# A change to a kernel

A Trainium2 kernel in raw Bass. Each change is traced through the code before it is run; then its result is given, and at the end why.

## The inputs

From the reference program:

~~~python
D_MODEL = 1024
BATCH = 1
SEQ = 1024
DEPTH = 1
N_MIXERS = 3
PLE_DIM = 256
EPS = 1e-6
ATTN_HEADS = 16
ATTN_KV_HEADS = 4
ATTN_HEAD_DIM = 64
WINDOW = 128
ATTN_BLOCK = 128
CONV_WIDTH = 31
SSM_EXPAND = 2
SSM_D_INNER = SSM_EXPAND * D_MODEL
SSM_HEAD_DIM = 64
SSM_HEADS = SSM_D_INNER // SSM_HEAD_DIM
SSM_GROUPS = 8
SSM_STATE = 128
SSM_CONV = 4
SSM_CHUNK = 128
MLP_HIDDEN = 4 * D_MODEL
kernel_name = "hybrid_swa_conformer_ssd_trunk"
~~~

The reference program's inputs, by name, type and shape:

~~~text
x: float32 [1, 1024, 1024]
p: float32 [1, 1, 1024, 256]
mix_norm_g: float32 [1, 1024]
mlp_norm_g: float32 [1, 1024]
ple_norm_g: float32 [1, 1024]
a_wqkv: float32 [1, 1024, 1536]
a_q_norm_g: float32 [1, 64]
a_k_norm_g: float32 [1, 64]
a_sinks: float32 [1, 16]
a_wo: float32 [1, 1024, 1024]
b_w_pw1: float32 [0, 1024, 2048]
b_b_pw1: float32 [0, 2048]
b_w_dw: float32 [0, 31, 1024]
b_b_dw: float32 [0, 1024]
b_ln_g: float32 [0, 1024]
b_ln_b: float32 [0, 1024]
b_w_pw2: float32 [0, 1024, 1024]
b_b_pw2: float32 [0, 1024]
c_w_in: float32 [0, 1024, 6176]
c_w_conv: float32 [0, 4, 4096]
c_b_conv: float32 [0, 4096]
c_dt_bias: float32 [0, 32]
c_A_log: float32 [0, 32]
c_D: float32 [0, 32]
c_norm_g: float32 [0, 2048]
c_w_out: float32 [0, 2048, 1024]
m_w1: float32 [1, 1024, 4096]
m_w2: float32 [1, 4096, 1024]
ple_w_proj: float32 [1, 256, 1024]
ple_w_gate: float32 [1, 1024, 1024]
~~~

## The kernel

This version passes the check below. Parts that the changes do not touch are left out, as marked.

~~~python
from contextlib import ExitStack
import concourse.bass as bass
from concourse import mybir
F32 = mybir.dt.float32
F32R = mybir.dt.float32r
U32 = mybir.dt.uint32
ALU = mybir.AluOpType
ACT = mybir.ActivationFunctionType
AX = mybir.AxisListType
P = 128
BANK = 512
EPS = 1e-6
WARM_UP = 26
HI, LO = 0, 1
PASSES = ((HI, HI), (HI, LO), (LO, HI))
# ... lines 16 to 30 left out
def trunk_layer(nc, x, x_turned, p_turned, head_cols, mlp_g, ple_g, wqkv, sinks, wo, w1, w2, w_proj, w_gate, out):
    T, D = x.shape
    H = sinks.shape[0]
    HD = wo.shape[0] // H
    QKV = wqkv.shape[1]
    KV = (QKV // HD - H) // 2
    G = H // KV
# ... lines 38 to 44 left out
    assert (KT, NB, G, KV, HD, NG, PT, NC) == (8, 8, 4, 4, 64, 8, 2, 2)
# ... lines 46 to 53 left out
    with ExitStack() as ctx:
        def sem(name):
            return ctx.enter_context(nc.semaphore(name))
        def sb(name, shape, dt, where=ctx):
            return where.enter_context(nc.sbuf_tensor(name, shape, dt))
# ... lines 59 to 86 left out
        nmax = sb("nmax", [P, 2, G], F32)
        rmax = sb("rmax", [P, 2, G], F32)
        denom = sb("denom", [P, 2, G], F32)
        rden = sb("rden", [P, 2, G], F32)
# ... lines 91 to 98 left out
        qT = sb("qT", [P, H, P], F32R, in_a)
        kT = sb("kT", [P, 2, KV, 2, P], F32R, in_a)
# ... lines 101 to 105 left out
        probs = sb("probs", [P, 2, G, P + 2], F32, in_a)
# ... lines 107 to 131 left out
        xT_of = ((xT[:, HI], xT[:, LO]), (xT1_hi[:], xT1_lo[:]))
# ... lines 133 to 186 left out
        pair = [ctx.enter_context(nc.psum_tensor(f"pair{i}", [P, 2, BANK], F32)) for i in range(4)]
        ps = [pair[i // 2][:, i % 2, :] for i in range(8)]
# ... lines 189 to 194 left out
        tsum = [WA_f[:, j, LO] for j in range(4)]
# ... lines 196 to 218 left out
        def summed_by(g, i):
            return 4 * (g - 1) + i
        def copied_by(g, name):
            order = ("z11", "z12", "z22") if g == 1 else ("z11", "z22", "z12")
            return 3 * (g - 1) + order.index(name) + 1
        def joined_after(q):
            g, i = group_of(q)
            if g == 1 and i in (1, 3):
                return ("z12", 1) if i == 1 else (None, 0)
            return {3: ("z12", 1), 4: ("z22", 2), 5: ("z11", 3), 6: ("z21", 4)}.get(i, (None, 0))
        raw2 = [wo_raw[:, k, :] for k in RAW2_WB]
        raw2 += [emb[:].rearrange("p b n -> p (b n)")[:, 0:D], emb[:].rearrange("p b n -> p (b n)")[:, D:2 * D],
                 act_buf[:].rearrange("p a n -> p (a n)")]
        R2 = len(raw2)
        def landed(n):
            return 16 * (n // R2 + 1) + (16 if n % R2 < len(RAW2_WB) else 0)
        def row_kept(b):
            return 16 * (3 if b < 2 else 2)
        units = []
        unit_of = {}
        for t in range(STEPS):
            for what in range(2 if PRODUCTS[t // NG][2] is None else 3):
                unit_of[t, what] = len(units)
                units.append((t, what))
        sums_of = [t for t in range(STEPS) if PRODUCTS[t // NG][2] is not None]
        def joined(t):
            return sums_of.index(t) + 1
        def operand(t, which, s):
            k0, n0 = ((0, 1), (0, 0), (1, 1), (1, 0))[t % 4]
            return uT[:, s, 4 * k0 + 2 * which:4 * k0 + 2 * which + 2, n0 * BANK:(n0 + 1) * BANK]
        def unit(t, what):
            return raw2[unit_of[t, what] % R2].rearrange("p (k n) -> p k n", k=2)
        posts = [(j, m, i) for j in range(len(PRODUCTS)) for m in range(4) for i in range(len(PRODUCTS[j][4]))]
        def post_tile(n):
            j, m, i = posts[n]
            r, c, op = PRODUCTS[j][4][i]
            return 4 * r + m, c, op
        def posted_by(b):
            return max(n for n in range(len(posts)) if post_tile(n)[0] == b) + 1
        def posts_until(j):
            return sum(1 for x in posts if x[0] <= j)
        pv_bank = ps[7]
        def proj_bank(X, b, par):
            if X == "q8" and isinstance(b, int) and b == 0:
# ... lines 263 to 269 stand in the diff
        x_in = sem("x_in")
        row_moved = [sem(f"row_moved{i}") for i in range(8)]
        ring_in = [sem(f"ring_in{i}") for i in range(2)]
        emb_in = sem("emb_in")
        out_done = sem("out_done")
        ident_ready = sem("ident_ready")
        half_ready = sem("half_ready")
        zeros_ready = sem("zeros_ready")
        dist_step = sem("dist_step")
        current_ready = sem("current_ready")
        bias_first = sem("bias_first")
        bias_full = sem("bias_full")
        w_hi = sem("w_hi")
        w_split = sem("w_split")
        wb_in = [sem(f"wb_in{k}") for k in range(KT)]
        wo_hi = sem("wo_hi")
        wo_lo = sem("wo_lo")
        x_squared = sem("x_squared")
        x_var = sem("x_var")
        x_rstd = sem("x_rstd")
        x_eps = sem("x_eps")
        columns_in = sem("columns_in")
        gq_ready = sem("gq_ready")
        xt_first = sem("xt_first")
        xt_in = sem("xt_in")
        x_scaled = sem("x_scaled")
        xT_hi = sem("xT_hi")
        xT_ready = sem("xT_ready")
        projected = {X: sem(f"{X}_projected") for X in PARTS}
        squared = {X: sem(f"{X}_squared") for X in PARTS}
        summed = {X: sem(f"{X}_summed") for X in PARTS}
        var_ready = {X: sem(f"{X}_var_ready") for X in PARTS}
        rstd_ready = {X: sem(f"{X}_rstd_ready") for X in PARTS}
        normed = {X: sem(f"{X}_normed") for X in PARTS}
        turned = {X: sem(f"{X}_turned") for X in PARTS}
        T_hi = {X: sem(f"{X}_T_hi") for X in PARTS}
        T_ready = {X: sem(f"{X}_T_ready") for X in PARTS}
        k_shifted = sem("k_shifted")
        v_staged = sem("v_staged")
        v_diffed = sem("v_diffed")
        dv_moved = sem("dv_moved")
        v_hi = sem("v_hi")
        v_ready = sem("v_ready")
        scores_ready = sem("scores_ready")
        wrapped = sem("wrapped")
# ... lines 315 to 379 left out
        def stand(eng, s, value):
            eng.wait_ge(s, value)
            if not isinstance(value, int):
                eng.sem_inc(passed, 1)
        def wait(eng, s, value):
            if not isinstance(value, int) or value > 0:
                eng.wait_ge(s, value)
# ... lines 387 to 402 left out
        def q_rows(odd, s):
            return slice(HD, P) if odd != (s == LO) else slice(0, HD)
        def q_heads(X, odd):
            at = 0 if X == "q0" else H // 2
            return slice(at + odd, at + H // 2, 2)
        def out_bank(b, odd, c):
            return ps[6] if isinstance(b, int) and (b, c) == (1, 0) else ps[2 * odd + c]
        last_pieces = ((7, slice(0, BANK // 2)), (6, slice(BANK // 2, BANK)))
# ... lines 411 to 414 left out
        def b_banks(odd):
            return (ps[6], ps[7]) if odd else (ps[4], ps[5])
# ... lines 417 to 419 left out
        def _(sp):
# ... lines 421 to 579 left out
            for s in range(NB * NC):
                c, b = piece_of(s)
                for i, (_, cols) in enumerate(last_pieces if s == NB * NC - 1 else ((0, slice(0, BANK)),)):
                    sp.wait_ge(out_ready, s + 1 + i)
                    there = slice(c * BANK + cols.start, c * BANK + cols.stop)
# ... lines 585 to 587 left out
        def _(pool):
# ... lines 589 to 594 left out
            def row_norm(squares, var_sem, rstd_sem, b):
                stand(pool, squares, b + 1)
# ... lines 597 to 599 left out
            def x_norm(b):
                stand(pool, x_squared, b + 1)
                pool.tensor_scalar(row_var[:], row_ssq[:], 1.0 / D, EPS, ALU.mult, ALU.add).then_inc(x_var, 1)
                pool.wait_ge(x_var, b + 1)
                pool.tensor_tensor(row_rstd[:], row_var[:], half[:, 0:1], ALU.pow).then_inc(x_rstd, 1)
                pool.tensor_scalar(row_eps[:], row_var[:], EPS, 1.0, ALU.mult, ALU.mult).then_inc(x_eps, 1)
                stand(pool, x_eps, b + 1)
            def scale_x(b):
                pool.wait_ge(xt_in, 16 * b + 16)
                pool.wait_ge(columns_in, 16)
                pool.tensor_tensor(xt[:], xt[:], mix_col.unsqueeze(2).to_broadcast([P, KT, P]),
                                   ALU.mult).then_inc(x_scaled, 1)
            def head_norm(X, b):
                stand(pool, summed[X], b + 1)
                pool.tensor_scalar(var[X][:], ssq[X][:], 1.0 / HD, row_eps[:], ALU.mult, ALU.add).then_inc(var_ready[X], 1)
                pool.wait_ge(var_ready[X], b + 1)
                pool.tensor_tensor(rstd[X][:], var[X][:], half[:, 0:NH[X]], ALU.pow).then_inc(rstd_ready[X], 1)
            pool.memset(kT[:].bitcast(F32), 0.0).then_inc(zeros_ready, 1)
            pool.memset(vprev[:], 0.0).then_inc(zeros_ready, 1)
            pool.memset(current[:], 1.0).then_inc(current_ready, 1)
            pool.wait_ge(current_ready, 1)
            pool.affine_select(out=current[:], in_=current[:], compare_op=ALU.is_ge, fill=0.0,
                               base=0, pattern=[[-1, P]], channel_multiplier=1).then_inc(current_ready, 1)
            pool.iota(dist[:], pattern=[[-1, 2 * P]], base=P, channel_multiplier=1,
                      allow_small_or_imprecise_dtypes=True).then_inc(dist_step, 1)
            pool.wait_ge(dist_step, 1)
            pool.affine_select(out=dist[:], in_=dist[:], compare_op=ALU.is_ge, fill=0.0,
                               base=P, pattern=[[-1, 2 * P]], channel_multiplier=1).then_inc(dist_step, 1)
            pool.wait_ge(dist_step, 2)
            pool.affine_select(out=dist[:], in_=dist[:], compare_op=ALU.is_ge, fill=0.0,
                               base=-1, pattern=[[1, 2 * P]], channel_multiplier=-1).then_inc(dist_step, 1)
            pool.wait_ge(dist_step, 3)
            pool.tensor_tensor(dist[:, 0:P], dist[:, 0:P], dist[:, P:2 * P], ALU.add).then_inc(dist_step, 1)
            pool.wait_ge(dist_step, 4)
            pool.affine_select(out=dist[:, P:2 * P], in_=dist[:, P:2 * P], compare_op=ALU.is_ge, fill=-1e3 * MASKED,
                               base=0, pattern=[[-1, P]], channel_multiplier=1).then_inc(dist_step, 1)
            pool.wait_ge(dist_step, 5)
            def bias_of(h, cols, ready):
                slope = 2.0 ** (-8.0 * (h + 1) / H)
                pool.tensor_scalar(bias[:, h, :], dist[:, cols], -slope, 1.0, ALU.mult, ALU.mult).then_inc(ready, 1)
            for h in range(H):
                if h == 11:
                    scale_x(1)
                    x_norm(0)
                    head_norm("k", 0)
                if h == 14:
                    head_norm("q0", 0)
                bias_of(h, slice(P, 2 * P), bias_first)
            def copy(to, what):
                return pool.tensor_scalar(to, what.bitcast(F32), 1.0, 1.0, ALU.mult, ALU.mult)
            def shift_k(b):
                stand(pool, scores_ready, 8 * b)
                copy(kT[:, :, :, 0, :].rearrange("p s v n -> p (s v) n"),
                     kT[:, :, :, 1, :].rearrange("p s v n -> p (s v) n")).then_inc(k_shifted, 1)
            def dv_hi_part(b):
                stand(pool, v_diffed, b + 1)
                if not (isinstance(b, int) and b == 0):
                    stand(pool, pv_done, 4 * b)
                copy(vz[:, 0, HI, :], vprev[:]).then_inc(dv_moved, 1)
            def keep_v(b):
                stand(pool, v_ready, 2 * b + 2)
                copy(vprev[:], vnext[:]).then_inc(dv_moved, 1)
            def mask_probs(t):
                stand(pool, pT_hi, t + 1)
                pool.affine_select(out=pT[:, HI, 0, :], in_=pT[:, HI, 1, :].bitcast(F32), compare_op=ALU.is_gt, fill=0.0,
                                   base=0, pattern=[[0, G], [-1, P]], channel_multiplier=1).then_inc(pT_masked, 1)
                stand(pool, pT_ready, t + 1)
                pool.affine_select(out=pT[:, LO, 0, :], in_=pT[:, LO, 1, :].bitcast(F32), compare_op=ALU.is_gt, fill=0.0,
                                   base=0, pattern=[[0, G], [-1, P]], channel_multiplier=1).then_inc(pT_masked, 1)
            def place_sinks(n, j):
                t, i = 4 * n + j, j % 2
                if not isinstance(t, int) or t >= 2:
                    stand(pool, exps_done, t - 1)
                pool.tensor_scalar(probs[:, i, :, P], sink[:, G * j:G * j + G], 1.0, 1.0, ALU.mult,
                                   ALU.mult).then_inc(sink_placed, 1)
            def body(n, last=False):
                head_norm("q8", n)
                place_sinks(n, 1)
                mask_probs(4 * n - 1)
                if not last:
                    x_norm(n + 1)
                    if not (isinstance(n, int) and n == NB - 2):
                        scale_x(n + 2)
                place_sinks(n, 2)
                dv_hi_part(n)
                mask_probs(4 * n)
                if not last:
                    head_norm("q0", n + 1)
                    keep_v(n)
                place_sinks(n, 3)
                if not last:
                    head_norm("k", n + 1)
                mask_probs(4 * n + 1)
                if not last:
                    shift_k(n + 1)
                    place_sinks(n + 1, 0)
                mask_probs(4 * n + 2)
            pool.wait_ge(consts_in, 16)
            place_sinks(0, 0)
            place_sinks(0, 1)
            head_norm("q8", 0)
            for j in range(GROUPS):
                if j == 3:
                    shift_k(1)
                pool.wait_ge(biased, G * (j + 1))
                for r in range(G):
                    bias_of(G * j + r, slice(0, P), bias_full)
# ... lines 707 to 732 left out
        def _(act):
            def hi_unit(u, kind, k, free=()):
                for s, v in free:
                    wait(act, s, v)
# ... lines 737 to 742 left out
                dst = split_to(kind, k, HI)
                nc.scalar.activation(dst, shaped(raw, dst), ACT.Copy).then_inc(w_hi, 1)
# ... lines 745 to 748 left out
            def x_squares(b):
                act.wait_ge(x_in, 16 * (b + 1))
                wait(act, x_rstd, b)
                nc.scalar.activation(xn[:], xb[:], ACT.Square, accum_out=row_ssq[:]).then_inc(x_squared, 1)
            def xT_hi_part(b, par):
                act.wait_ge(x_scaled, b + 2)
                if not (isinstance(b, int) and b == 1):
                    act.wait_ge(projected["q8"], b - 1)
                nc.scalar.activation(xT_of[par][HI], xt[:], ACT.Copy).then_inc(xT_hi, 1)
            def first_xT_hi(hf):
                act.wait_ge(x_scaled, hf + 1)
                nc.scalar.activation(xT[:, HI, 4 * hf:4 * hf + 4, :], xt[:, 4 * hf:4 * hf + 4, :],
                                     ACT.Copy).then_inc(xT_hi, 1)
            def part_squares(X, b, par):
                act.wait_ge(projected[X], b + 1)
                if isinstance(b, int) and b == 0:
                    if X == "q0":
                        act.wait_ge(turned["k"], 1)
                    if X == "q8":
                        act.wait_ge(summed["q0"], 1)
                elif X == "q0":
                    act.wait_ge(summed["q8"], b)
                elif X == "k":
                    act.wait_ge(summed["q0"], b + 1)
                else:
                    act.wait_ge(turned["k"], b + 1)
                cols = NH[X] * HD
                nc.scalar.activation(kn[:, 0:cols], proj_bank(X, b, par)[:, 0:cols], ACT.Square).then_inc(squared[X], 1)
            def stage_v(b, par):
                act.wait_ge(projected["k"], b + 1)
                wait(act, v_ready, 2 * b)
                wait(act, dv_moved, 2 * b)
                act.wait_ge(x_rstd, b + 1)
                nc.scalar.activation(vnext[:], proj_bank("k", b, par)[:, KV * HD:2 * KV * HD], ACT.Copy,
                                     scale=row_rstd[:]).then_inc(v_staged, 1)
            def v_hi_part(b):
                act.wait_ge(v_staged, b + 1)
                wait(act, pv_done, 4 * b)
                nc.scalar.activation(vz[:, 1, HI, :], vnext[:], ACT.Copy).then_inc(v_hi, 1)
            def k_hi_part(b, par):
                act.wait_ge(turned["k"], b + 1)
                if isinstance(b, int) and b == 0:
                    act.wait_ge(zeros_ready, 1)
                wait(act, k_shifted, b)
                nc.scalar.activation(kT[:, HI, :, 1, :], proj_bank("k", b, par)[:].rearrange("p (a n) -> p a n", a=KV),
                                     ACT.Copy, scale=gk_col).then_inc(T_hi["k"], 1)
            def q_hi_part(X, b, odd):
                act.wait_ge(turned[X], b + 1)
                wait(act, scores_ready, 8 * b + (-4 if X == "q0" else 0))
                rows = q_rows(odd, HI)
                nc.scalar.activation(qT[rows, q_heads(X, odd), :], turn_bank[rows, :].rearrange("p (a n) -> p a n", a=G),
                                     ACT.Copy, scale=gq_s[rows, :]).then_inc(T_hi[X], 1)
            def exps(n, j):
                t, i = 4 * n + j, j % 2
                act.wait_ge(nmax_ready, t + 1)
                act.wait_ge(sink_placed, t + 1)
                for r in range(G):
                    row = probs[:, i, r, 0:P + 1]
                    ex = nc.scalar.activation(row, row, ACT.Exp, bias=nmax[:, i, r:r + 1],
                                              accum_out=denom[:, i, r:r + 1])
                ex.then_inc(exps_done, 1)
            def pT_hi_part(t, odd):
                act.wait_ge(probs_turned, t + 1)
                wait(act, pv_done, t)
                nc.scalar.activation(pT[:, HI, 1, :], pT_bank[odd][:], ACT.Copy).then_inc(pT_hi, 1)
            def attention_out(n, j):
                t = 4 * n + j
                act.wait_ge(w_split, U_W1)
                act.wait_ge(pv_done, t + 1)
                mine = slice(HD * (j % 2), HD * (j % 2 + 1))
                flat = RES[:].rearrange("p b n -> p (b n)")
                for odd in range(2):
                    moved = nc.scalar.activation(flat[odd * HD:(odd + 1) * HD, bass.ds(n * D + j * 2 * P, 2 * P)],
                                                 pv_bank[mine, odd * 2 * P:(odd + 1) * 2 * P], ACT.Copy)
                moved.then_inc(attended, 1)
            def before(n, j, lag):
                return (n, j - lag) if j >= lag else (n - 1, j - lag + GROUPS)
            def last_part(n, j):
                t = 4 * n + j
                if j == 0:
                    wo_hi_unit(1)
                    exps(n, j)
                    pT_hi_part(t - 1, (j - 1) % 2)
                    attention_out(n - 1, 2)
                    q_hi_part("q8", n, 0)
                    q_hi_part("q8", n, 1)
                    wo_hi_unit(2)
                    wo_hi_unit(3)
                    return
                if j == 2:
                    oT_hi_half(1, 0)
                pT_hi_part(t - 1, (j - 1) % 2)
                attention_out(*before(n, j, 2))
                if j == 1:
                    v_hi_part(n)
# ... lines 844 to 937 left out
            def h_squares(b, summed_sem, base, bb):
                act.wait_ge(attended, NB * GROUPS)
                wait(act, uT_done, 2 * bb)
                stand(act, summed_sem, base + 2 * b + 2)
# ... lines 942 to 950 left out
            def step(b, odd, last=False):
# ... lines 952 to 954 left out
                uT_hi_part(b - 2, b - 2, b_banks(odd))
# ... lines 956 to 994 left out
            def take(q):
# ... lines 996 to 999 left out
                y, z = pair[2 if g % 2 == 1 else 3], pair[0]
# ... lines 1001 to 1095 left out
            def gate(q):
# ... lines 1097 to 1102 left out
                if c in (0, 3):
                    wait(act, out_ready, q - 1)
# ... lines 1105 to 1202 left out
        def _(dve):
            def lo_unit(u, kind, k):
                raw = ring[:, k % 2, :]
                dst, top = split_to(kind, k, LO), split_to(kind, k, HI)
# ... lines 1207 to 1209 left out
                nc.vector.tensor_tensor(dst, shaped(raw, dst), top.bitcast(F32), ALU.subtract).then_inc(w_split, 1)
            def xT_lo_part(b, par):
                dve.wait_ge(xT_hi, b + 2)
                nc.vector.tensor_tensor(xT_of[par][LO], xt[:], xT_of[par][HI].bitcast(F32),
# ... lines 1214 to 1219 left out
            def first_xT_lo(hf):
                dve.wait_ge(xT_hi, hf + 1)
                nc.vector.tensor_tensor(xT[:, LO, 4 * hf:4 * hf + 4, :], xt[:, 4 * hf:4 * hf + 4, :],
# ... lines 1223 to 1229 left out
            def head_scale(X, b, par):
                dve.wait_ge(rstd_ready[X], b + 1)
                if X == "k":
                    dve.wait_ge(v_staged, b + 1)
                cols = NH[X] * HD
                if X != "k":
                    wait(dve, turned[X], b)
                    nc.vector.tensor_tensor(
                        heads[X].rearrange("p (h d) -> p h d", d=HD),
                        proj_bank(X, b, par)[:, 0:cols].rearrange("p (h d) -> p h d", d=HD),
                        rstd[X][:].unsqueeze(2).to_broadcast([P, NH[X], HD]), ALU.mult).then_inc(normed[X], 1)
                    return
                nc.vector.tensor_tensor(
                    heads[X].rearrange("p (h a d) -> p h a d", a=2, d=HD),
                    proj_bank(X, b, par)[:, 0:cols].rearrange("p (h d) -> p h d", d=HD).unsqueeze(2)
                    .to_broadcast([P, NH[X], 2, HD]),
                    rstd[X][:].unsqueeze(2).unsqueeze(3).to_broadcast([P, NH[X], 2, HD]), ALU.mult
                ).then_inc(normed[X], 1)
            def k_lo_part(b, par):
                dve.wait_ge(T_hi["k"], b + 1)
                nc.vector.scalar_tensor_tensor(
                    out=kT[:, LO, :, 1, :], in0=proj_bank("k", b, par)[:].rearrange("p (a n) -> p a n", a=KV),
                    scalar=gk_col, in1=kT[:, HI, :, 1, :].bitcast(F32), op0=ALU.mult,
                    op1=ALU.subtract).then_inc(T_ready["k"], 1)
            def q_lo_part(X, b, odd):
                high, low = q_rows(odd, HI), q_rows(odd, LO)
                dve.wait_ge(T_hi[X], 2 * b + (1 + odd))
                nc.vector.scalar_tensor_tensor(
                    out=qT[low, q_heads(X, odd), :], in0=turn_bank[high, :].rearrange("p (a n) -> p a n", a=G),
                    scalar=gq_s[high, :], in1=qT[high, q_heads(X, odd), :].bitcast(F32), op0=ALU.mult,
                    op1=ALU.subtract).then_inc(T_ready[X], 1)
            def v_diff(b):
                dve.wait_ge(v_staged, b + 1)
                if isinstance(b, int) and b == 0:
                    dve.wait_ge(zeros_ready, 2)
                wait(dve, dv_moved, 2 * b)
                nc.vector.tensor_tensor(vprev[:], vprev[:], vnext[:], ALU.subtract).then_inc(v_diffed, 1)
            def v_lo_part(b):
                dve.wait_ge(v_hi, b + 1)
                nc.vector.tensor_tensor(vz[:, 1, LO, :], vnext[:], vz[:, 1, HI, :].bitcast(F32),
                                        ALU.subtract).then_inc(v_ready, 1)
                dve.wait_ge(dv_moved, 2 * b + 1)
                nc.vector.tensor_tensor(vz[:, 0, LO, :], vprev[:], vz[:, 0, HI, :].bitcast(F32),
                                        ALU.subtract).then_inc(v_ready, 1)
            def add_bias(n, j, first):
                t, i = 4 * n + j, j % 2
# ... lines 1276 to 1285 stand in the diff
                            dve.wait_ge(bias_first, G * (j + 1))
                        else:
                            dve.wait_ge(bias_full, G * (j + 1))
                        wait(dve, probs_turned, t - 1)
# ... lines 1290 to 1296 stand in the diff
                                               in1=nsink[:, G * j:G * j + G], op0=ALU.mult,
                                               op1=ALU.min).then_inc(nmax_ready, 1)
            def invert(n, j):
                t, i = 4 * n + j, j % 2
                dve.wait_ge(exps_done, t + 1)
                nc.vector.reciprocal(rden[:, i, :], denom[:, i, :]).then_inc(rden_ready, 1)
            def scale_probs(n, j):
                t, i = 4 * n + j, j % 2
                dve.wait_ge(rden_ready, t + 1)
                nc.vector.tensor_tensor(probs[:, i, :, 0:P], probs[:, i, :, 0:P],
                                        rden[:, i, :].unsqueeze(2).to_broadcast([P, G, P]),
                                        ALU.mult).then_inc(probs_ready, 1)
            def pT_lo_part(t, odd):
                dve.wait_ge(pT_hi, t + 1)
                nc.vector.tensor_tensor(pT[:, LO, 1, :], pT_bank[odd][:], pT[:, HI, 1, :].bitcast(F32),
                                        ALU.subtract).then_inc(pT_ready, 1)
            def last_part(n, j):
                t = 4 * n + j
                if j == 0:
                    add_bias(n, j, False)
                    wo_lo_unit(1)
                    head_scale("q8", n, 1)
                    pT_lo_part(t - 1, (j - 1) % 2)
                    v_diff(n)
                if j == 1:
                    q_lo_part("q8", n, 0)
                    q_lo_part("q8", n, 1)
                    add_bias(n, j, False)
                    pT_lo_part(t - 1, (j - 1) % 2)
                    v_lo_part(n)
                    wo_lo_unit(2)
                    wo_lo_unit(3)
                if j == 2:
                    add_bias(n, j, False)
                    oT_lo_half(1, 0)
                    pT_lo_part(t - 1, (j - 1) % 2)
                    wo_lo_unit(4)
                if j == 3:
                    add_bias(n, j, False)
                    pT_lo_part(t - 1, (j - 1) % 2)
                    wo_lo_unit(5)
                invert(n, j)
                scale_probs(n, j)
                if j == 3:
# ... lines 1341 to 1386 left out
            def wo_lo_unit(k):
                dve.wait_ge(wo_hi, k + 1)
                nc.vector.tensor_tensor(wo_s[:, LO, k, :], wo_raw[:, k, :], wo_s[:, HI, k, :].bitcast(F32),
                                        ALU.subtract).then_inc(wo_lo, 1)
            def oT_lo_half(b, hf):
                dve.wait_ge(oT_hi, 2 * b + (hf + 1))
                nc.vector.tensor_tensor(oT[:, hf, LO, :], flat[:, bass.ds(b * D + hf * BANK, BANK)],
# ... lines 1394 to 1431 left out
            def add_attention(b, odd):
# ... lines 1433 to 1435 left out
                for c in range(NC):
                    nc.vector.tensor_tensor(flat[:, bass.ds(b * D + c * BANK, BANK)], out_bank(b, odd, c)[:],
# ... lines 1438 to 1443 left out
            def uT_lo_part(b, bb, banks):
                for hf in range(2):
                    dve.wait_ge(uT_hi, 2 * bb + (hf + 1))
                    nc.vector.tensor_tensor(uT[:, LO, 4 * hf:4 * hf + 4, bass.ds(b * P, P)],
# ... lines 1448 to 1450 left out
            def step(b, odd, last=False):
# ... lines 1452 to 1454 left out
                add_attention(b, odd)
                uT_lo_part(b - 2, b - 2, b_banks(odd))
# ... lines 1457 to 1480 left out
            def t1_second():
                dve.wait_ge(t_step, 1)
                nc.vector.tensor_tensor(tsum[T1], tsum[T1], u(LO, 0, 1), ALU.add).then_inc(t_step, 1)
            def t1_third():
                dve.wait_ge(t_step, 2)
                nc.vector.tensor_tensor(tsum[T1], tsum[T1], u(LO, 0, 0), ALU.subtract).then_inc(t_sum, 1)
# ... lines 1487 to 1489 left out
            def t2_second():
                dve.wait_ge(t_step, 3)
                nc.vector.tensor_tensor(tsum[T2], tsum[T2], u(LO, 1, 1), ALU.add).then_inc(t_sum, 1)
# ... lines 1493 to 1495 left out
            def t3_second():
                dve.wait_ge(t_step, 5)
                nc.vector.tensor_tensor(tsum[T3], tsum[T3], u(LO, 0, 0), ALU.subtract).then_inc(t_sum, 1)
# ... lines 1499 to 1501 left out
            def t4_second():
                dve.wait_ge(t_step, 5)
                nc.vector.tensor_tensor(tsum[T4], tsum[T4], u(LO, 1, 0), ALU.add).then_inc(t_sum, 1)
            def t_lo_part(j):
                dve.wait_ge(t_hi, j + 1)
                nc.vector.tensor_tensor(t_s[:, j, LO], tsum[j], t_s[:, j, HI].bitcast(F32),
                                        ALU.subtract).then_inc(t_ready, 1)
            def a_sum_part(g, i):
                if i not in (1, 2, 3, 4):
                    return
                dst = a_source(g, i)
                if i == 1:
                    dve.wait_ge(w1_in[g % 2], 32 * ((g + 1) // 2))
                    add = nc.vector.tensor_tensor(dst, w1_quadrant(g, 0, 1), w1_quadrant(g, 1, 1), ALU.add)
                if i == 2:
                    dve.wait_ge(a_sum, summed_by(g, 1))
                    add = nc.vector.tensor_tensor(dst, a_source(g, 1), w1_quadrant(g, 0, 0), ALU.subtract)
                if i == 3:
                    dve.wait_ge(a_sum, summed_by(g, 2))
                    add = nc.vector.tensor_tensor(dst, w1_quadrant(g, 1, 0), a_source(g, 2), ALU.subtract)
                if i == 4:
                    if g == 1:
                        dve.wait_ge(z_ready, 8)
                    add = nc.vector.tensor_tensor(dst, w1_quadrant(g, 0, 0), w1_quadrant(g, 0, 1), ALU.subtract)
# ... lines 1526 to 1534 left out
            def a_lo_part(q):
                g, i = group_of(q)
                dve.wait_ge(a_hi, q + 1)
                nc.vector.tensor_tensor(a_slot[q % 4][:, LO], a_source(g, i), a_slot[q % 4][:, HI].bitcast(F32),
                                        ALU.subtract).then_inc(a_ready, 1)
            def join_chains(q):
# ... lines 1541 to 1545 left out
                y, z, x = pair[2 if g % 2 == 1 else 3], pair[0], pair[1]
# ... lines 1547 to 1553 left out
                if g == 1 and name == "z12":
                    nc.vector.tensor_tensor(buf, pair[3][:], buf, ALU.add).then_inc(z12_part, 1)
# ... lines 1556 to 1591 left out
            def op_lo_part(t):
                for which in range(2):
                    dve.wait_ge(op_hi, 2 * t + which + 1)
                    nc.vector.tensor_tensor(operand(t, which, LO), unit(t, which), operand(t, which, HI).bitcast(F32),
# ... lines 1596 to 1664 left out
            def post(n):
# ... lines 1666 to 1672 left out
                cols = slice(c * BANK, (c + 1) * BANK)
                bank = ps[4 * (posts[n][0] % 2) + posts[n][1]]
                nc.vector.tensor_tensor(RES[:, b, cols], RES[:, b, cols], bank[:], op).then_inc(posted, 1)
            def uT_lo_part_d(i):
                for hf in range(2):
                    dve.wait_ge(uT_hi, 2 * (NB + i) + (hf + 1))
                    there = u_late[:, :, 4 * hf:4 * hf + 4, i * P:(i + 1) * P]
                    nc.vector.tensor_tensor(there[:, LO], d_banks(i)[hf][:].rearrange("p (k n) -> p k n", k=4),
# ... lines 1681 to 1715 left out
            def add_gated(s):
                c, b = piece_of(s)
                cols = slice(c * BANK, (c + 1) * BANK)
                dve.wait_ge(sig_ready, s + 1)
                if s == NB * NC - 1:
                    for i, (at, half_cols) in enumerate(last_pieces):
# ... lines 1722 to 1725 left out
                        res_cols = slice(c * BANK + half_cols.start, c * BANK + half_cols.stop)
# ... lines 1727 to 1740 left out
            def form(name):
# ... lines 1742 to 1757 left out
                x, y, op = {"T1": lambda: (b12, b11, ALU.subtract), "T2": lambda: (b22, gate_raw["T1"], ALU.subtract),
# ... lines 1759 to 1761 left out
                            "S3": lambda: (there, part("A11", LO), ALU.add),
                            "S2": lambda: (gate_raw["A22"], gate_raw["S3"], ALU.subtract),
                            "S4_first": lambda: (part("A12", HI), there, ALU.subtract),
                            "S4": lambda: (there, part("A12", LO), ALU.add)}[name]()
                nc.vector.tensor_tensor(there, x, y, op).then_inc(gate_sum, 1)
            def gate_lo_part(name):
# ... lines 1768 to 1770 left out
                nc.vector.tensor_tensor(gate_operand(name, LO), gate_raw[name], gate_operand(name, HI).bitcast(F32),
# ... lines 1772 to 1781 left out
            def eT_lo_part(k):
                dve.wait_ge(eT_hi, k + 1)
                nc.vector.tensor_tensor(eT[:, LO, k, :], emb_row(k), eT[:, HI, k, :].bitcast(F32),
# ... lines 1785 to 1835 left out
        def _(pe):
            def project_first(X, *parts):
                w, at = {"k": (wq_kv, 0), "q0": (wq_q, 0), "q8": (wq_q, BANK)}[X]
                for m, unit_k in parts:
# ... lines 1840 to 1842 left out
                    if m == HI:
                        pe.wait_ge(w_hi, u + 1)
                    else:
                        pe.wait_ge(w_split, u + 1)
                    for kt in (2 * unit_k, 2 * unit_k + 1):
                        for s in (HI, LO) if m == HI else (HI,):
                            mm = nc.tensor.matmul(proj_bank(X, 0, 0)[:], xT[:, s, kt, :], w[:, m, kt, at:at + BANK],
                                                  start=(m == HI and kt == 0 and s == HI), stop=(m == LO and kt == KT - 1))
                if parts[-1] == (LO, KT // 2 - 1):
                    mm.then_inc(projected[X], 1)
            def project(X, b, par, kts=range(KT)):
                if kts[0] == 0:
                    pe.wait_ge(xT_ready, b + 2)
                    if X == "q0":
                        pe.wait_ge(T_ready["k"], b)
                    if X == "k":
                        pe.wait_ge(normed["q8"], b)
                    if X == "q8":
                        pe.wait_ge(normed["q0"], b + 1)
                w, at = {"k": (wq_kv, 0), "q0": (wq_q, 0), "q8": (wq_q, BANK)}[X]
                for kt in kts:
                    for i, (s, m) in enumerate(PASSES):
                        mm = nc.tensor.matmul(proj_bank(X, b, par)[:], xT_of[par][s][:, kt, :], w[:, m, kt, at:at + BANK],
                                              start=(kt == 0 and i == 0), stop=(kt == KT - 1 and i == 2))
                if kts[-1] == KT - 1:
                    mm.then_inc(projected[X], 1)
            def turn_k(b, par):
                pe.wait_ge(normed["k"], b + 1)
                for v in range(KV):
                    mm = nc.tensor.transpose(proj_bank("k", b, par)[:, v * P:(v + 1) * P], kn[:, v * P:(v + 1) * P], ident[:])
                mm.then_inc(turned["k"], 1)
            def turn_q(X, b):
                pe.wait_ge(normed[X], b + 1)
                if X == "q8":
                    pe.wait_ge(T_ready["q0"], 2 * b + 2)
                else:
                    wait(pe, T_ready["q8"], 2 * b)
                for a in range(4):
                    mm = nc.tensor.transpose(turn_bank[:, a * P:(a + 1) * P],
                                             heads[X][:, a * P:(a + 1) * P], ident[:])
                mm.then_inc(turned[X], 1)
            def scores(n, j):
                t = 4 * n + j
# ... lines 1886 to 1898 stand in the diff
                wait(pe, pT_ready, t - 1)
                for r in range(G):
                    mm = nc.tensor.transpose(pT_bank[j % 2][:, pos(r) * P:(pos(r) + 1) * P],
                                             probs[:, j % 2, r, 0:P], ident[:])
                mm.then_inc(probs_turned, 1)
            def weigh_values(n, j):
                t = 4 * n + j
                pe.wait_ge(pT_ready, t + 1)
                pe.wait_ge(v_ready, 2 * n + 1)
                wait(pe, attended, t)
                done = 0
                for kt in (1, 0):
                    if kt == 0:
                        pe.wait_ge(pT_masked, 2 * t + 2)
                        pe.wait_ge(v_ready, 2 * n + 2)
                    for s, m in PASSES:
                        at = 2 * HD * (j // 2)
                        mm = nc.tensor.matmul(pv_bank[:], vz[:, kt, s, at:at + 2 * HD], pT[:, m, kt, :],
                                              start=(done == 0), stop=(done == 5))
                        done += 1
                mm.then_inc(pv_done, 1)
            def before(n, j, lag):
                return (n, j - lag) if j >= lag else (n - 1, j - lag + GROUPS)
            def body(n, par, first=False, last=False):
                for j in range(GROUPS):
                    scores(n, j)
                    if j == 0 and last:
                        project_out(0, False, ks=range(0, 1), cs=range(0, 1))
                    if j == 0 and not last:
                        if first:
                            project_first("q8", (HI, 3), (LO, 2), (LO, 3))
                        else:
                            project("q8", n, par, kts=Q8_TAIL)
                        project("q0", n + 1, 1 - par, kts=range(0, 4))
                    if j == 1:
                        if not last:
                            project("q0", n + 1, 1 - par, kts=range(4, KT))
                        turn_q("q8", n)
                        if not last:
                            project("k", n + 1, 1 - par, kts=range(0, 2))
                    if j == 2 and not last:
                        project("k", n + 1, 1 - par, kts=range(2, KT))
                    if j == 3 and not last:
# ... lines 1942 to 1958 left out
            def project_out(b, odd, ks=range(KT), cs=range(NC)):
# ... lines 1960 to 1968 left out
                wait(pe, h_added, 2 * b - 2)
                for k in ks:
# ... lines 1971 to 1975 left out
                    for c in cs:
                        for i, (s, m) in enumerate(PASSES):
                            mm = nc.tensor.matmul(out_bank(b, odd, c)[:], oT[:, hf, s, k % 4 * P:(k % 4 + 1) * P],
                                                  wo_s[:, m, k, c * BANK:(c + 1) * BANK],
                                                  start=(k == 0 and i == 0), stop=(k == KT - 1 and i == 2))
                    if k % 4 == 3 and NC - 1 in cs:
                        mm.then_inc(wo_half, 1)
# ... lines 1983 to 1987 left out
            project_first("k", (HI, 0), (HI, 1), (LO, 0), (HI, 2), (LO, 1), (HI, 3), (LO, 2), (LO, 3))
            project_first("q0", (HI, 0), (HI, 1), (LO, 0), (LO, 1), (HI, 2), (HI, 3), (LO, 2), (LO, 3))
            turn_k(0, 0)
            project_first("q8", (HI, 0), (HI, 1), (LO, 0), (HI, 2), (LO, 1))
# ... lines 1992 to 2005 left out
            def turn_h(b, bb, banks):
# ... lines 2007 to 2010 left out
                wait(pe, uT_ready, 2 * bb - 2)
                for hf in range(2):
                    for k in range(4):
                        kt = 4 * hf + k
                        mm = nc.tensor.transpose(banks[hf][:, k * P:(k + 1) * P], hn[:, kt * P:(kt + 1) * P], ident[:])
                    mm.then_inc(uT_done, 1)
            def step(b, odd):
                project_out(b, odd)
                turn_h(b - 2, b - 2, b_banks(odd))
# ... lines 2020 to 2024 left out
            for i in range(2 * MT):
# ... lines 2026 to 2034 left out
                wait(pe, z_squared, i - 3)
                for kt in range(KT):
                    for q, (s, r) in enumerate(PASSES):
                        mm = nc.tensor.matmul(ps[i % 4][:], w1_s[:, s, kt, m * P:(m + 1) * P],
                                              uT[:, r, kt, th * BANK:(th + 1) * BANK],
                                              start=(kt == 0 and q == 0), stop=(kt == KT - 1 and q == 2))
                mm.then_inc(z_ready, 1)
# ... lines 2042 to 2049 left out
            def product(q):
# ... lines 2051 to 2054 left out
                if i == 0:
# ... lines 2056 to 2059 left out
                    wait(pe, zq_ready, 4 * (g - 2))
                if i in (1, 5) and g == 1:
                    pe.wait_ge(z_squared, 8)
                if i == 1:
                    wait(pe, z_added, 3 * (g - 2) + (2 if g == 2 else 1))
                if i in (2, 4) or (i == 3 and g > 1):
                    pe.wait_ge(z_copied, copied_by(g, {2: "z11", 3: "z22", 4: "z12"}[i]))
                if i == 5:
                    wait(pe, z_added, 3 * (g - 2) + 3)
                if i == 6:
                    pe.wait_ge(z_added, 3 * (g - 1) + 2)
                chain = {1: pair[0], 3: pair[3] if g == 1 else pair[0], 5: pair[1]}.get(i, pair[2 if g % 2 == 1 else 3])
                opens, closes = i in (0, 1, 5) or (g == 1 and i == 3), i in (3, 5, 6) or (g == 1 and i == 1)
                for m in range(2):
                    for k in range(4):
                        for n, (s, r) in enumerate(PASSES):
                            mm = nc.tensor.matmul(chain[:, m, :], a_slot[q % 4][:, s, k, m * P:(m + 1) * P],
                                                  right(i)(r)[:, k, :], start=(opens and k == 0 and n == 0),
                                                  stop=(closes and k == 3 and n == 2), skip_group_check=True)
                mm.then_inc(prod_done, 1)
            for q in range(NP):
                product(q)
            def contract(t):
# ... lines 2083 to 2089 left out
                for m in range(4):
                    for k in range(2):
                        for n, (s, r) in enumerate(PASSES):
                            mm = nc.tensor.matmul(ps[4 * (j % 2) + m][:], operand(t, 0, s)[:, k, m * P:(m + 1) * P],
                                                  operand(t, 1, r)[:, k, :], start=(g == 0 and k == 0 and n == 0),
                                                  stop=(g == NG - 1 and k == 1 and n == 2), skip_group_check=True)
                mm.then_inc(step_done, 1)
            def turn_d(i):
# ... lines 2098 to 2107 left out
                for hf in range(2):
                    for k in range(4):
                        kt = 4 * hf + k
                        mm = nc.tensor.transpose(d_banks(i)[hf][:, k * P:(k + 1) * P], hn[:, kt * P:(kt + 1) * P], ident[:])
                    mm.then_inc(uT_done, 1)
# ... lines 2113 to 2116 left out
            def gate(name, m, ks=range(4)):
# ... lines 2118 to 2129 left out
                for k in ks:
                    for q, (u, r) in enumerate(PASSES):
                        mm = nc.tensor.matmul(ps[at][:], gate_operand(left, u)[:, k, m * P:(m + 1) * P],
# ... lines 2133 to 2135 left out
                if ks[-1] == 3:
                    mm.then_inc(gate_done, 1)
            def embed(s):
# ... lines 2139 to 2152 left out
                for at, cols in last_pieces if s == NB * NC - 1 else ((ps.index(embed_bank(s)), slice(0, BANK)),):
                    if s == NB * NC - 1 and at != 7:
                        pe.wait_ge(gated, s)
                    for k in range(PT):
                        for q, (u, m) in enumerate(PASSES):
                            mm = nc.tensor.matmul(ps[at][:, cols], eT[:, u, k, b * P:(b + 1) * P],
                                                  wp_s[:, m, k, c * BANK + cols.start:c * BANK + cols.stop],
                                                  start=(k == 0 and q == 0), stop=(k == PT - 1 and q == 2))
                    mm.then_inc(proj_done, 1)
# ... lines 2162 to 2216 left out
~~~

## The check

Each version is built for the chip and then run in the instruction-level simulator with its race detector on. The run must end, and the outputs must be finite and agree with the reference within bounds. A version can fail by a data race, a semaphore race, a deadlock, NaN or inf, wrong values, a read of memory that it has not written, or a refusal by the build. The simulator fills memory that was never written with NaN and refuses most reads of bytes that still belong to an earlier tile.

## Change 1, to the kernel above

~~~diff
--- before.py
+++ after.py
@@ -263,7 +263,7 @@
                 return ps[7]
             return ps[1 - par] if X == "k" else ps[par]
         score_bank = (ps[2], ps[3])
-        score_keys = [bank.rearrange("p (h a n) -> p h a n", h=2, a=2) for bank in score_bank]
+        score_keys = pair[1][:].rearrange("p b (h a n) -> p b h a n", h=2, a=2)
         pT_bank = (ps[4], ps[5])
         consts_in = sem("consts_in")
         gain_in = sem("gain_in")
@@ -1276,10 +1276,10 @@
                 if first:
                     dve.wait_ge(current_ready, 2)
                 for half_bank in range(2):
-                    stand(dve, scores_ready, 2 * t + (1 + half_bank))
-                    nc.vector.copy_predicated(score_keys[half_bank][:, :, 0, :],
+                    stand(dve, scores_ready, 2 * t + 2)
+                    nc.vector.copy_predicated(score_keys[:, :, half_bank, 0, :],
                                               current[:].bitcast(U32).unsqueeze(1).to_broadcast([P, 2, P]),
-                                              score_keys[half_bank][:, :, 1, :]).then_inc(wrapped, 1)
+                                              score_keys[:, :, half_bank, 1, :]).then_inc(wrapped, 1)
                 for r in range(G):
                     if r == 0:
                         if first:
@@ -1290,7 +1290,7 @@
                     if r % 2 == 0:
                         stand(dve, wrapped, 2 * t + (1 + r // 2))
                     nc.vector.tensor_tensor_reduce(
-                        probs[:, i, r, 0:P], score_keys[r // 2][:, r % 2, 0, :],
+                        probs[:, i, r, 0:P], score_keys[:, r % 2, r // 2, 0, :],
                         bias[:, G * j + r, :], 1.0, 0.0, ALU.add, ALU.max, rmax[:, i, r:r + 1]).then_inc(biased, 1)
                 dve.wait_ge(biased, 4 * t + 4)
                 nc.vector.scalar_tensor_tensor(out=nmax[:, i, :], in0=rmax[:, i, :], scalar=-1.0,
@@ -1886,13 +1886,15 @@
                 pe.wait_ge(T_ready["q0" if j < 2 else "q8"], 2 * n + 2)
                 pe.wait_ge(T_ready["k"], n + 1)
                 wait(pe, biased, 4 * t)
-                for r in range(G):
-                    dst = score_bank[r // 2][:, (r % 2) * 2 * P:(r % 2 + 1) * 2 * P]
+                for h in range(G // 2):
                     for m in (HI, LO):
-                        mm = nc.tensor.matmul(dst, qT[:, G * j + r, :], kT[:, m, j, :, :].rearrange("p a n -> p (a n)"),
-                                              start=(m == HI), stop=(m == LO))
-                    if r % 2 == 1:
-                        mm.then_inc(scores_ready, 1)
+                        for odd in range(2):
+                            rows = slice(0, P) if m == HI else q_rows(odd, HI)
+                            mm = nc.tensor.matmul(score_bank[odd][:, h * 2 * P:(h + 1) * 2 * P], qT[rows, G * j + 2 * h + odd, :],
+                                                  kT[rows, m, j, :, :].rearrange("p a n -> p (a n)"),
+                                                  start=(m == HI), stop=(m == LO))
+                            if (h, m) == (1, LO):
+                                mm.then_inc(scores_ready, 1)
             def turn_probs(n, j):
                 t = 4 * n + j
                 pe.wait_ge(probs_ready, t + 1)
~~~

### Trace

1. The diff in its own order.
- Setup: `score_keys` stops being a list of two views (one for `ps[2]`, one for `ps[3]`) and becomes one view of `pair[1]` with axes p, b, h, a, n.
- `add_bias`, first part: both `stand` calls now use `2 * t + 2`. Each `copy_predicated` takes a fixed h and both banks, and still increments `wrapped`.
- `add_bias`, second part: the `tensor_tensor_reduce` of head r reads bank `r % 2`, half `r // 2`.
- `scores`: the order becomes h, then m, then odd. Banks are chosen by `odd`, the LO pass contracts 64 rows, and `scores_ready` is incremented at `(h, m) == (1, LO)`.

2. Shape of the new view. `pair[i]` is `[P, 2, BANK]`, and `ps = [pair[i // 2][:, i % 2, :] ...]`, so `pair[1]` is exactly `ps[2]` and `ps[3]`. The 512 columns split as h=2, a=2, n=128. `score_keys[:, :, half_bank, 0, :]` is `[P, 2, 128]` with element steps 512 and 1 after the partition step. The mask `current[:].bitcast(U32).unsqueeze(1).to_broadcast([P, 2, P])` has the same shape, `[128, 2, 128]`. All later steps stay inside one 4 KiB two-bank row per partition.

3. May a Vector instruction span two banks? The Trainium skill's advanced details page says that trn2 allows one instruction to read several PSUM banks. For the write side, the kernel already carries `in0=pair[3][:]`-style reads across a pair, but the printed lines show no paired PSUM write. The element type is fp32, the 4-byte width required of writes, and partition access is unchanged. The one-bank limit is stated for matmul output. No printed rule is broken by this write.

4. Do writer and reader agree on where each head lies?
- PE: h=0, odd=0 is head r=0 in `ps[2]` columns 0:256. h=0, odd=1 is r=1 in `ps[3]` columns 0:256. h=1, odd=0 is r=2 in `ps[2]` columns 256:512. h=1, odd=1 is r=3 in `ps[3]` columns 256:512.
- DVE: r=0 reads b=0, h=0; r=1 reads b=1, h=0; r=2 reads b=0, h=1; r=3 reads b=1, h=1.

These agree. `kT[rows, m, j, :, :]` flattens as (a n), so columns 0:128 of each half are the a=0 (previous) keys and 128:256 the a=1 (current) keys. The copy moves a=1 over a=0 under the mask, as before. `bias[:, G * j + r, :]` and `rmax[:, i, r:r + 1]` keep plain r, so the head index matches `G * j + 2 * h + odd`.

5. Which rows does the LO pass take? `q_rows(odd, HI)` evaluates `odd != (0 == 1)`. For odd=0 that is false, giving rows 0:64; for odd=1 it is true, giving rows 64:128. The high part of q is written by `q_hi_part` at `rows = q_rows(odd, HI)`, for heads `slice(at + odd, at + H // 2, 2)` with `at` 0 or 8. The parity of `G * j + 2 * h + odd` is `odd`, since G is 4. Head 5 (j=1, h=0, odd=1) therefore has its high part at 64:128, and that is what the matmul reads.

6. Is the key present in both halves? `head_scale("k", ...)` writes `heads` with a=2 copies of each key head, each 64 wide. The transpose takes 128 columns per v, so partitions 0:64 and 64:128 of `kT` hold the same key. `k_lo_part` writes `kT[:, LO, :, 1, :]` over all partitions, and `shift_k` copies all partitions to a=0. The zero memset covers block 0. The 64-row slice has been written on either side.

7. Does the arithmetic hold? The HI pass over 128 rows gives q_hi·k_hi + q_lo·k_hi. The LO pass now gives q_hi·k_lo only; q_lo·k_lo is dropped. `PASSES` drops that same product in every projection. It is second order in the split residue, well below the terms retained. Finite and close.

8. Accumulation bits, by hand for one t:
- `ps[2]` start, columns 0:256.
- `ps[3]` start, columns 0:256.
- `ps[2]` LO adds.
- `ps[3]` LO adds.
- `ps[2]` start, columns 256:512.
- `ps[3]` start, columns 256:512.
- `ps[2]` LO adds.
- `ps[3]` LO adds.

The PSUM page says a `first_mm` clears bits over the entire bank for the quadrants written. Does any start fall between a start and its add in the same bank? No: the two open groups are always in different banks, and the start at h=1 comes after both h=0 groups have closed. It clears bits and leaves data, so columns 0:256 survive.

9. Row tiles. LO odd=0 uses rows 0:64 and LO odd=1 uses rows 64:128; these may run together in the array. Different row tiles in one bank at once would collide. They target `score_bank[0]` and `score_bank[1]`, which are `ps[2]` and `ps[3]`. Every HI matmul uses all rows, so it shares row groups with each LO neighbour: before LO odd=1, the last write of `ps[3]` was the full-row HI odd=1. Start partitions 0 and 64 are legal tile rows, and both operands are sliced by the same `rows`. Output partitions are 0:128 throughout.

10. Counts on `scores_ready`. The condition fires for odd=0 and for odd=1, two increments per t as before. At t=0 the values reach 1 and 2; at t=5, 11 and 12; at t=31, 63 and 64. The first now means `ps[2]` is whole, the second that both are. Both DVE stands ask for `2 * t + 2`, so neither cross-bank copy starts while PE is still writing `ps[3]`. Matmuls complete in program order, so the final increment covers all eight. The number of `stand` calls stays two per t, leaving `passed` counts as they were.

11. Other waiters. `shift_k(b)` asks 8·b: for b=1 that is all four groups of block 0. `q_hi_part` for q0 asks 8b−4: at b=1 that is 4, the end of j=1, the last reader of heads 0 to 7. For q8 it asks 8b, the end of the prior block. Only even totals are used there, so the moved first increment cannot release them early.

12. `wrapped` and the reduces. Copy h=0 raises it to 2t+1 and completes heads 0 and 1 in both banks; r=0 waits for `2 * t + 1`, and r=1 follows behind that wait. Copy h=1 raises it to 2t+2, which r=2 awaits before heads 2 and 3 are read. Does the read of h=0 overlap the h=1 write? Their columns differ, and both instructions are on DVE.

13. Overwrite by the next group. PE has `wait(pe, biased, 4 * t)`, for example 20 at t=5: all four reduces of t=4 have finished, and each follows a wait on its copy. So neither bank is in use by DVE when the h=0 starts arrive. Other users of `ps[2]` and `ps[3]`, such as `out_bank` with odd=1, have left-out waits; their dependence on the finished reduces is not altered by the printed change.

14. Weighing. No fault has been found. The riskiest access is the `copy_predicated` across both banks at h=0, because the old wait on one bank would not have covered it; `stand(dve, scores_ready, 2 * t + 2)` closes it. The riskiest layout point, the 64-row LO pass, is closed by `rows = q_rows(odd, HI)` in `q_hi_part` and by separate banks for each parity. A small doubt remains about builder rules for 64-row F32R matmuls and for a predicated write over two banks. The forecast is that the version passes.

Verdict before the run: it passes the check (chance of passing: 88 in 100).

### Result

The version passed the check. It also gave the right result on a Trainium2 chip.

## Why change 1 passed

A near version failed with a data race:

~~~text
PsumBankConflict: PSUM bank conflict (core 0): DVE READ(pair1) and the earlier PE WRITE(pair1) both use PSUM bank 2, partitions 0-31, and nothing orders them: the earlier instruction is PE instruction #103 and engine DVE is only synchronized with PE instructions through #102.
Prior Instruction I-5317 :  PE Matmult out=[dt.float32@pair1_set+256:[[1024, 128], [1, 256]]] in=[dt.float32r@kT_set:[[2048, 128], [1, 256]], dt.float32r@qT_set+256:[[2048, 128], [1, 128]]] start_tensor_calc=True stop_tensor_calc=False tile_size=(128, 128) tile_position=(0, 0) 
[cut]
~~~

From that version to this one:

~~~diff
--- before.py
+++ after.py
@@ -649,5 +649,5 @@
                 return pool.tensor_scalar(to, what.bitcast(F32), 1.0, 1.0, ALU.mult, ALU.mult)
             def shift_k(b):
-                stand(pool, scores_ready, 16 * b)
+                stand(pool, scores_ready, 8 * b)
                 copy(kT[:, :, :, 0, :].rearrange("p s v n -> p (s v) n"),
                      kT[:, :, :, 1, :].rearrange("p s v n -> p (s v) n")).then_inc(k_shifted, 1)
@@ -795,5 +795,5 @@
             def q_hi_part(X, b, odd):
                 act.wait_ge(turned[X], b + 1)
-                wait(act, scores_ready, 16 * b + (-8 if X == "q0" else 0))
+                wait(act, scores_ready, 8 * b + (-4 if X == "q0" else 0))
                 rows = q_rows(odd, HI)
                 nc.scalar.activation(qT[rows, q_heads(X, odd), :], turn_bank[rows, :].rearrange("p (a n) -> p a n", a=G),
@@ -1277,5 +1277,5 @@
                     dve.wait_ge(current_ready, 2)
                 for half_bank in range(2):
-                    stand(dve, scores_ready, 4 * t + (2 + 2 * half_bank))
+                    stand(dve, scores_ready, 2 * t + 2)
                     nc.vector.copy_predicated(score_keys[:, :, half_bank, 0, :],
                                               current[:].bitcast(U32).unsqueeze(1).to_broadcast([P, 2, P]),
@@ -1894,5 +1894,5 @@
                                                   kT[rows, m, j, :, :].rearrange("p a n -> p (a n)"),
                                                   start=(m == HI), stop=(m == LO))
-                            if m == LO:
+                            if (h, m) == (1, LO):
                                 mm.then_inc(scores_ready, 1)
             def turn_probs(n, j):
~~~

The easiest place to break is the two-bank view. Each `copy_predicated` now touches `ps[2]` and `ps[3]` together, while the matmuls of `h=1` write columns 256:512 of those same banks.

Two facts keep it right. The increment stands under `if (h, m) == (1, LO)`, and both copies ask for `stand(dve, scores_ready, 2 * t + 2)`. That value arrives only with the last of the eight matmuls of the group, so PE has left both banks.

The near version incremented at every `m == LO`, four per group, and let the first copy go at `4 * t + 2`. That value is met after the two `h=0` LO matmuls. The next PE instruction is the `h=1`, HI, `odd=0` matmul into `ps[2]`.

The message shows that write: `pair1_set+256`, `start_tensor_calc=True`, one past the #102 that DVE had waited for. The DVE read is likely the first `copy_predicated`; its instruction is not printed.

Disjoint columns do not help. The PSUM skill page states the deciding rule: two engines may not use one bank and quadrant at once, whatever the address. The message applies it to bank 2, partitions 0-31.

The trace in hindsight. The forecast was right. Step 10 decided it: increments of 1 and 2 at t=0, 11 and 12 at t=5, 63 and 64 at t=31, with both copies waiting for the even total. Step 13 covers the other direction: `wait(pe, biased, 4 * t)` gives 20 at t=5, the reduces of t=0 to 4. Step 13 leaves the waits of `out_bank` to left-out lines, and step 6 takes `heads["k"]` to be `kn`, whose definition is not printed. The result settles step 14's doubts about 64-row F32R matmuls and a predicated write across two banks: the build accepted both and the chip gave the right result.

To carry over. When one Vector instruction is widened to span two PSUM banks, check that its wait covers the last matmul into either bank, including matmuls to columns it does not touch.
